# A change to a kernel

A Trainium2 kernel in raw Bass. Each change is traced through the code before it is run; then its result is given, and at the end why.

## The inputs

From the reference program:

~~~python
D_MODEL = 1024
BATCH = 1
SEQ = 256
DEPTH = 1
D_MIX = D_MODEL
HEAD_DIM = 64
G_WIDTH = D_MIX // 4
R_WIDTH = 3 * D_MIX // 8
M_WIDTH = D_MIX - G_WIDTH - R_WIDTH
G_HEADS = G_WIDTH // HEAD_DIM
R_HEADS = R_WIDTH // HEAD_DIM
M_HEADS = M_WIDTH // HEAD_DIM
CHUNK = 128
W_LORA = 64
A_LORA = 64
G_LORA = 128
CONV_K = 3
G_PROJ = 2 * G_WIDTH
R_PROJ = 3 * R_WIDTH + W_LORA + A_LORA + G_LORA
M_PROJ = 4 * M_WIDTH + 4 * M_HEADS
P_IN = G_PROJ + R_PROJ + M_PROJ
N_EXPERTS = 32
TOP_K = 4
D_FF = D_MODEL
SWIGLU_LIMIT = 7.0
SWIGLU_ALPHA = 1.702
MOE_BLOCK = 256
LN_EPS = 1e-5
RWKV_GN_EPS = 64e-5
DEEPNORM_ALPHA = (2 * DEPTH) ** 0.25
DEEPNORM_BETA = (8 * DEPTH) ** -0.25
kernel_name = 'hybrid_gmlp_rwkv7_mlstm_moe_encoder'
~~~

The reference program's inputs, by name, type and shape:

~~~text
x: float32 [1, 256, 1024]
w_in: float32 [1, 1024, 3480]
gmlp_ln_g: float32 [1, 256]
gmlp_ln_b: float32 [1, 256]
gmlp_ws: float32 [1, 4, 128, 128]
gmlp_bs: float32 [1, 4, 128]
rwkv_mu: float32 [1, 2, 1408]
rwkv_w0: float32 [1, 2, 384]
rwkv_w2: float32 [1, 2, 64, 384]
rwkv_a0: float32 [1, 2, 384]
rwkv_a2: float32 [1, 2, 64, 384]
rwkv_g2: float32 [1, 128, 384]
rwkv_k_k: float32 [1, 384]
rwkv_k_a: float32 [1, 384]
rwkv_r_k: float32 [1, 6, 64]
rwkv_ln_g: float32 [1, 384]
rwkv_ln_b: float32 [1, 384]
mlstm_conv_w: float32 [1, 3, 768]
mlstm_conv_b: float32 [1, 768]
mlstm_gate_b: float32 [1, 24]
mlstm_ln_g: float32 [1, 384]
w_out: float32 [1, 1024, 1024]
ln1_g: float32 [1, 1024]
ln1_b: float32 [1, 1024]
router_w: float32 [1, 1024, 32]
router_b: float32 [1, 32]
exp_w1: float32 [1, 32, 1024, 2048]
exp_b1: float32 [1, 32, 2048]
exp_w2: float32 [1, 32, 1024, 1024]
exp_b2: float32 [1, 32, 1024]
ln2_g: float32 [1, 1024]
ln2_b: float32 [1, 1024]
~~~

## The kernel

This version passes the check below. Parts that the changes do not touch are left out, as marked.

~~~python
import numpy as np
import concourse.bass as bass
from concourse import mybir
from contextlib import ExitStack
P = 128
D = 1024
S = 256
KD = D // P
NCH = S // P
HD = 64
RH = 6
RW = RH * HD
NP = RH // 2
GW = 256
NE = 32
# ... lines 16 to 32 left out
ALPHA = 2.0 ** 0.25
# ... lines 34 to 53 left out
        before = (row < col) if d == 0 else (row > col)
# ... lines 55 to 82 left out
OUT_ORDER = ((0, 1), (5, 6), (2, 3), (7, 4))
TOK_TILES = [(p, c) for p in "FGH" for c in range(NCH)]
def encoder_kernel(nc, t, out, dbg=None):
# ... lines 86 to 91 left out
    with ctx:
# ... lines 93 to 98 left out
        bank = [ctx.enter_context(nc.psum_tensor(f"bank{i}", [P, 512], f32)) for i in range(8)]
# ... lines 100 to 122 left out
        def pview(b, o, *shape):
            n = int(np.prod(shape))
            a = bank[b][:, o:o + n]
            names = "abcd"[:len(shape)]
            if len(shape) == 1:
                return a
            return a.rearrange(f"p ({' '.join(names)}) -> p {' '.join(names)}",
                               **{k: v for k, v in zip(names[1:], shape[1:])})
# ... lines 131 to 133 left out
        x_tok = view(carve(2048), NCH, D)
        o_xT = carve(2048)
        xT = view(o_xT, KD, S)
# ... lines 137 to 163 left out
        top[0] = o_even + SLOT + KD * NE + NE + 2 * KD - NP * S
# ... lines 165 to 226 left out
        wout = [rview(h, 0, KD, 512) for h in range(2)]
        top[0] = o_even + SLOT
        assert o_cst == o_xT + SLOT
        LN_GAP = 2 * F - (2 * KD * NE + KD * NE + NE + 2 * KD + 2 * NE + D)
        rw = view(carve(KD * NE), KD, NE)
        rb = view(carve(NE), NE)
        lncol = view(carve(2 * KD), 2, KD)
        rwg = view(carve(2 * KD * NE), 2, KD, NE)
# ... lines 235 to 239 left out
        mr = view(carve(NCH * 8), NCH, 8)
        mlg = view(carve(NCH * NE), NCH, NE)
        mcum = view(carve(NCH * NE), NCH, NE)
        msk = view(carve(NCH * NE), NCH, NE)
        gates = view(carve(NCH * NE), NCH, NE)
        al_id = view(carve(P), P)
        o_fixed = o_even + SLOT
        assert top[0] <= o_fixed + 4 * D
        top[0] = o_fixed + 5 * D
        fixed_w1 = view(o_fixed, 2, 2 * F)
        fixed_w2 = view(o_fixed + 4 * D, 1, D)
        posm = view(carve(NCH * (NE * MAXPASS + 1)), NCH, NE * MAXPASS + 1)
        gatex = view(carve(NCH * (NE * MAXPASS + 1)), NCH, NE * MAXPASS + 1)
        small = view(carve(32), 32)
        bias = view(carve(F), F)
        lnraw = kst[:, C_TRI0:C_TRI0 + P]
        hot = view(carve(NE * MAXPASS + 1), NE * MAXPASS + 1)
        sel = view(carve(NCH * SLOTS), NCH, SLOTS)
        esel = view(carve(SLOTS), SLOTS)
        all_gT = (kst[:, C_ONES:C_ONES + P], hot[:, 0:P])
        gsel = view(carve(NCH * P), NCH, P)
        o_xs = carve(512)
        xs = view(o_xs, 4, P)
        ur = view(o_xs, 512)
        gT = view(carve(S), S)
        hr = view(carve(512), 512)
        sg = xsr = view(carve(512), 512)
        o_hT = carve(512)
# ... lines 268 to 273 stand in the diff
        BUF = ((False, o_even), (True, 4), (True, 5), (True, 2), (True, 3), (False, POOLN - 2 * SLOT), (False, o_cst),
               (True, 0), (True, 1), (False, o_xT))
        def buffer(b, *shape):
            in_ring, o = BUF[b]
            return rview(o, 0, *shape) if in_ring else view(o, *shape)
        w1b = [buffer(b, 2, 2 * F) for b in range(NBUF)]
        w2b = [buffer(b, 4, D) for b in range(NBUF)]
        lne = buffer(5, 2, 2, D)[:, 0]
        read_order = [(e, q) for e in range(NE - 2) for q in range(6)]
        read_order += [(e, q) for e in (NE - 2, NE - 1) for q in range(4)]
        read_order += [(e, q) for e in (NE - 2, NE - 1) for q in (4, 5)]
        stream = [r for r in read_order if r not in ((FIXED_E, 0), KEPT)]
        nth = {r: n for n, r in enumerate(stream)}
        assert len(stream) == NBUF * LOADS
        ident = kst[:, C_ID:C_ID + P]
        tri0 = kst[:, C_TRI0:C_TRI0 + P]
        ones = kst[:, C_ONES:C_ONES + P]
        iota = kst[:, C_IOTA:C_IOTA + P]
        def scan_const(o, n):
            return cst[:, o - NKEEP:o - NKEEP + n]
        bones = scan_const(C_BONE, P)
        hsel = scan_const(C_HSEL, 2)
        def mask_nq(d):
            return scan_const(C_MASK2 + 3 * P * d, 256)
        def mask_mp(d):
            return scan_const(C_MASK2 + 3 * P * d + P, 256)
        def tri(d, inclusive):
            return scan_const(C_MASK2 + 3 * P * d + P * inclusive, P)
# ... lines 302 to 340 left out
        s_y = sem("residual_sum_ready")
# ... lines 342 to 401 left out
        s_mix = sem("out_proj_done")
        s_x1 = sem("x1_ready")
        s_x1t = sem("residual_sum_transposed")
        s_x1e = sem("residual_sumT_evacuated")
        s_lg = sem("logits_done")
# ... lines 407 to 472 left out
        def _(sp):
            def load_piece(p):
                _, n, slot = PIECES[p]
                sp.dma_start(rview(slot, 0, KD * n), t["w_in_" + p]).then_inc(s_piece[p], 16)
            x_T = t["x_T"].rearrange("p (k s) -> p k s", k=KD)
            sp.dma_start(xT[:, 0:4], x_T[:, 0:4]).then_inc(s_xT[0], 16)
            _, n, slot = PIECES["C"]
            sp.dma_start(rview(slot, 0, KD * P), t["w_in_C"][:, 0:KD * P]).then_inc(s_first, 16)
            sp.dma_start(xT[:, 4:8], x_T[:, 4:8]).then_inc(s_xT[1], 16)
            sp.dma_start(rview(slot, KD * P, KD * (n - P)), t["w_in_C"][:, KD * P:]).then_inc(s_piece["C"], 16)
# ... lines 483 to 488 left out
            sp.dma_start(x_tok, x_d).then_inc(s_late, 16)
# ... lines 490 to 499 left out
            sp.dma_start(wout[0], w_out[:, :, 0:512]).then_inc(s_wout, 16)
            sp.wait_ge(s_proj, NT + 6)
            sp.dma_start(wout[1], w_out[:, :, 512:1024]).then_inc(s_wout, 16)
# ... lines 503 to 545 left out
                        load(loop_from + j, FIRST + g * GROUP + (NBUF + j) // 6, (NBUF + j) % 6)
                for n in range(loop_from + per * rounds, len(stream)):
                    written_out(n)
            sp.wait_ge(s_ops, NP)
            load(0, 0, 0)
            sp.dma_start(rw, t["router_w"][0].rearrange("(k p) e -> p k e", p=P)).then_inc(s_rw, 16)
            sp.dma_start(rb, row_bc(t["router_b"][0])).then_inc(s_rw, 16)
            sp.dma_start(lncol, t["ln1_cols"].rearrange("p (a k) -> p a k", a=2)).then_inc(s_rw, 16)
            sp.wait_ge(s_grow, 2)
            sp.dma_start(rows_d, row1[0:RH].rearrange("p d t -> p (d t)")).then_inc(s_mrow, 16)
            sp.wait_ge(s_mrow, 16)
            row = rows_d[1:RH].rearrange("h n -> (h n)")
            sp.dma_start(rowb[:, 1:RH].rearrange("p h d t -> p (h d t)"), row_bc(row)).then_inc(s_mb[1], 16)
            sp.wait_ge(s_o, NP - 1)
            load(1, 0, 1)
            sp.wait_ge(s_arg, RH)
            load(2, 0, 2)
            sp.wait_ge(s_o, NP)
            load(3, 0, 3)
            sp.wait_ge(s_ot, NP)
            load(4, 0, 4)
            sp.wait_ge(s_grp, 7)
            sp.dma_start(lnr, ln_rows[:, 0:2]).then_inc(s_late, 16)
            for g in range(2):
                sp.dma_start(bias[NE * g:NE * g + NE], t["exp_b1"][0][:, F * g:F * g + F]).then_inc(s_bias, 16)
            for g in (2, 3):
                sp.dma_start(bias[NE * g:NE * g + NE], t["exp_b2"][0]).then_inc(s_bias, 16)
            load(5, 0, 5)
# ... lines 574 to 582 stand in the diff
            sp.dma_start(fixed_w1[:, 0:1], ew1[FIXED_E][0][:, 0:1]).then_inc(s_fixed, 16)
            sp.wait_ge(s_x1, NCH)
            sp.dma_start(w1b[9][:, 1], ew1[1][3][:, 1]).then_inc(s_buf[9], 16)
            sp.wait_ge(s_rexp, 1)
            sp.wait_ge(s_moe, 2)
            sp.wait_ge(s_gath, 1)
            sp.dma_start(fixed_w1[:, 1:2], ew1[FIXED_E][0][:, 1:2]).then_inc(s_fixed, 16)
            sp.wait_ge(s_pos, 1)
            rows4 = t["ln_rows"][0, 2 * D:4 * D].rearrange("(a q n) -> a q n", a=4, q=4)
            for i in range(4):
                sp.dma_start(lnraw[32 * i:32 * i + 4], rows4[i]).then_inc(s_late2, 16)
            weight_stream(0, 1)
            npass = sp.value_load(npass_i[0:1, 0:1], min_val=1, max_val=MAXPASS)
            with sp.If(npass > 1):
                with sp.Fori(1, npass) as p:
                    sp.wait_ge(s_w2, p * (2 * NE))
                    for n in range(NBUF):
                        load(n, *stream[n])
                    weight_stream(p * NE, p * 2 + 1)
            for n in range(4):
                if n < 3:
                    sp.wait_ge(s_fin, n + 1)
                else:
                    sp.wait_ge(s_finp, 1)
                c, cols = n // 2, slice(512 * (n % 2), 512 * (n % 2) + 512)
                sp.dma_start(out_d[:, c, cols], x_tok[:, c, cols]).then_inc(s_out, 16)
            sp.wait_ge(s_out, 16 * 4)
        @block.scalar
        def _(act):
# ... lines 612 to 619 left out
            def base_of(i):
# ... lines 621 to 624 left out
                if i < NR:
# ... lines 626 to 629 left out
                    A(base[:, i % 2], bank[i % 4][:, 0:S], ACT.Copy, scale=own[:, m:m + 1]).then_inc(s_base, 1)
# ... lines 631 to 663 left out
            A(vtok[:, 0], bank[4][:, 0:RW], ACT.Copy)
            A(vtok[:, 1], bank[5][:, 0:RW], ACT.Copy).then_inc(s_vev, 1)
# ... lines 666 to 668 left out
            A(gate_r[:, 0], bank[6][:, 0:RW], ACT.Copy)
            A(gate_r[:, 1], bank[7][:, 0:RW], ACT.Copy).then_inc(s_vev, 1)
# ... lines 671 to 678 left out
            def key_scales(pt):
# ... lines 680 to 682 left out
                A(b["rrk"], rT[:, pt], ACT.Copy, scale=par("rk", pt))
                A(b["kka"], kT[:, pt], ACT.Copy, scale=par("ka", pt)).then_inc(s_ksc, 1)
# ... lines 685 to 691 left out
            def token_values(j):
                act.wait_ge(s_proj, NT + j + 1)
                A(mv[:, j, :, 0:HD], bank[(NT + j) % 4][:, 0:RW].rearrange("p (h e) -> p h e", h=RH),
                  ACT.Copy).then_inc(s_base, 1)
            def out_gates(j):
# ... lines 697 to 699 left out
                A(gt[:, j - 2], b[:, RW:RW + 24], ACT.Copy).then_inc(s_base, 1)
# ... lines 701 to 737 left out
            def turned_in(pt, n, d):
                act.wait_ge(s_xn, 2 * NL * pt + 2 * n + d + 1)
                y = pview(1 + 4 * d, 0, 4, P)
                if n < NL - 1:
                    A(by_late(ym[:, d], d, n + 1), split(y, d, n + 1), ACT.Copy).then_inc(s_xup, 1)
                else:
                    A(ym[:, d], y, ACT.Copy).then_inc(s_xup, 1)
            def identities():
                for d in range(2):
                    A(ym[:, d], ident.unsqueeze(1).broadcast_to([P, 4, P]), ACT.Copy).then_inc(s_yid, 1)
            act.wait_ge(s_ops, NP - 1)
            identities()
            for pt in range(NP):
                for n in range(1, NL):
# ... lines 752 to 754 left out
                    for d in range(2):
                        act.wait_ge(s_tt, 12 * pt + 2 * n + d - 1)
                        A(tT[:, d], pview(4 * d + 2, 0, 2, P), ACT.Copy).then_inc(s_tev, 1)
                        if n == 2:
                            A(bktok[:, d], pview(4 * d + 2, 256, 2, P), ACT.Copy).then_inc(s_bkev, 1)
# ... lines 760 to 772 left out
                for step in range(2):
                    for d in range(2):
                        c = d if step == 0 else 1 - d
                        act.wait_ge(s_w, 4 * pt + 2 * step + d + 1)
                        A(wbuf[:, d, c::2], pview(4 * d, 0, 2, HD), ACT.Copy).then_inc(s_wev, 1)
                    if step == 0:
                        factors(2 * pt + 1)
                    for d in range(2):
                        c = d if step == 0 else 1 - d
                        act.wait_ge(s_u, 4 * pt + 2 * step + d + 1)
                        A(ubuf[:, d, c::2], pview(4 * d + 2, 256, 4, HD)[:, c::2], ACT.Copy).then_inc(s_uev, 1)
                    if step == 0:
                        for d in range(2):
                            act.wait_ge(s_h, 2 * pt + d + 1)
                            for h in range(2):
                                hp = slice(HD * h, HD * h + HD)
                                last = A(hst[hp, d, hp], bank[4 * d][hp, 0:HD], ACT.Copy, scale=gam[hp, pt, d:d + 1])
                            last.then_inc(s_hev, 1)
                act.wait_ge(s_o, pt + 1)
                A(oT, pview(3, 0, NCH, P), ACT.Copy).then_inc(s_oTe, 1)
                if pt < NP - 1:
                    identities()
            for g in range(3):
                act.wait_ge(s_gT, g + 1)
                A(xT[:, 2 * g:2 * g + 2, :], pview(g, 0, 2, S), ACT.Copy).then_inc(s_gTe, 1)
            inv_root("m")
            inv_root("r")
            act.wait_ge(s_gT, 4)
            A(xT[:, 6:8, :], pview(3, 0, 2, S), ACT.Copy).then_inc(s_gTe, 1)
            def wide_root(n):
                act.wait_ge(s_var2, n)
                v = mvar[:, (n - 1) % 2, 1:2]
                achain[0] += 1
                A(v, v, ACT.Ln).then_inc(s_ach, 1)
                act.wait_ge(s_ach, achain[0])
# ... lines 808 to 818 stand in the diff
                last = A(gates[:, c], lg[:, c], ACT.Exp, bias=small[:, c:c + 1])
            last.then_inc(s_rexp, 1)
            nc.scalar.preload_act_table_set("sigmoid_and_others")
            act.wait_ge(s_moe, 1)
            def gate_sigmoid(it):
                act.wait_ge(s_hg, it + 1)
                A(sg, hr, ACT.Sigmoid, scale=1.702).then_inc(s_hs, 1)
            def token_rows(it, older=None):
                act.wait_ge(s_gath, it + 1)
                if older is not None:
                    act.wait_ge(s_hm, older * 2 + 2)
                for h in range(2):
                    A(xsr[:, 256 * h:256 * h + 256], bank[7][:, 256 * h:256 * h + 256], ACT.Copy).then_inc(s_xsr, 1)
            def gate_turned(it, b):
                act.wait_ge(s_gts, it + 1)
                A(gT, bank[b][:, 0:S], ACT.Copy).then_inc(s_gtev, 1)
            def all_gates_turned(p):
                act.wait_ge(s_gpt, p + 1)
                for c in range(NCH):
                    last = A(all_gT[c][2 * NE:], bank[7][2 * NE:, P * c:P * c + P], ACT.Copy, scale=small[2 * NE:, 13:14])
                last.then_inc(s_gpe, 1)
            def hidden_turned(it, dst, b):
                act.wait_ge(s_htr, it + 1)
                A(dst, pview(b, 0, 4, P), ACT.Copy).then_inc(s_htev, 1)
            def tokens(it, after=None):
                act.wait_ge(s_gtr2, it + 1)
                if after is not None:
                    act.wait_ge(s_ht, after + 1)
                for h in range(2):
                    A(xs[:, 2 * h:2 * h + 2], pview(6, 256 * h, 2, P), ACT.Copy).then_inc(s_xs, 1)
            def expert_out(it, b):
                act.wait_ge(s_w2, it * 2 + 2)
                A(ysb, bank[b][:, :], ACT.Copy).then_inc(s_yev, 1)
# ... lines 852 to 878 left out
            for c in range(NCH):
                act.wait_ge(s_var2, NCH + c + 1)
                v = mvar[:, c, 1:2]
                if c:
                    A(small[:, 23:24], mvar[:, c, 0:1], ACT.Copy, scale=-1.0).then_inc(s_ach, 1)
# ... lines 884 to 887 left out
                if c == 0:
                    act.wait_ge(s_spr, 1)
                    for i in range(2):
                        A(lne[:, 0, 512 * i:512 * i + 512], bank[4 + i][:, :], ACT.Copy).then_inc(s_spe, 1)
            act.wait_ge(s_std2, 2 * NCH)
            achain[0] += 1
            A(small[:, 23:24], small[:, 23:24], ACT.Copy, scale=mvar[:, 1, 1:2]).then_inc(s_ach, 1)
            act.wait_ge(s_ach, achain[0])
            A(x_tok[:, 1, 512:1024], bank[3][:, :], ACT.Identity, bias=small[:, 23:24],
              scale=mvar[:, 1, 1:2]).then_inc(s_cen, 1)
            act.wait_ge(s_spr, 2)
            A(lne[:, 1, 512:1024], bank[7][:, :], ACT.Copy).then_inc(s_spe, 1)
        @block.tensor
        def _(pe):
            mm = nc.tensor.matmul
            tr = nc.tensor.transpose
# ... lines 904 to 914 left out
            def t_tile(i):
# ... lines 916 to 922 left out
                w = rview(PIECES[p][2], KD * col, KD, P)
                for k in range(KD):
                    if i == 0 and k == 4:
                        pe.wait_ge(s_xT[1], 16)
                    last = mm(bank[i % 4][:, 0:S], w[:, k], xT[:, k], start=(k == 0), stop=(k == KD - 1))
                last.then_inc(s_proj, 1)
            def tok_tile(j):
# ... lines 930 to 933 left out
                w = rview(PIECES[p][2], 0, KD, n)
                for k in range(KD):
                    last = mm(bank[(NT + j) % 4][:, 0:n], xT[:, k, P * c:P * c + P], w[:, k, :],
                              start=(k == 0), stop=(k == KD - 1))
# ... lines 938 to 967 left out
            for c in range(NCH):
                for pt in range(NP):
                    last = tr(bank[4 + c][:, P * pt:P * pt + P], vT[:, pt, P * c:P * c + P], ident)
# ... lines 971 to 982 left out
            for k in range(4):
                for c in range(NCH):
                    last = tr(bank[4 + k // 2][0:RH, S * (k % 2) + P * c:S * (k % 2) + P * c + P],
                              gt[:, c, RH * k:RH * k + RH], ident)
# ... lines 987 to 1007 left out
            def weigh(h):
# ... lines 1009 to 1012 left out
                nd = pview(7, 0, 2, NCH, 65)
# ... lines 1014 to 1019 left out
            def gate_cols():
                pe.wait_ge(s_grow, 2)
                for kind, r in ((0, row3), (1, row0)):
                    for d in range(2):
                        for c in range(NCH):
                            i = 12 * (2 * kind + d) + RH * c
                            tr(bank[7][:, i:i + RH], r[0:RH, d, P * c:P * c + P], ident[0:RH, 0:RH])
            def scans_turned(pt, b):
# ... lines 1028 to 1030 left out
                for c in range(NCH):
                    last = tr(bank[b][:, P * c:P * c + P], oT[:, c], ident)
# ... lines 1033 to 1046 left out
            for pt in range(NP):
# ... lines 1048 to 1060 left out
                def key_products(d):
# ... lines 1062 to 1065 left out
                    for c in range(NCH):
                        for h in range(2):
                            hp = slice(HD * h, HD * h + HD)
                            last = mm(pview(key_bank(pt, d, h), 0, 2, 256)[:, c], kt[hp, d, c],
# ... lines 1070 to 1072 left out
                def neighbours(d):
                    pe.wait_ge(s_prev, 4 * pt + 2 * d + 2)
                    for j in range(4):
                        last = mm(pview(4 * d + 1, 0, 4, P)[:, j], ym[:, d, j], ident, is_transpose=True, start=(j == 0),
                                  stop=False, skip_group_check=True)
                    last.then_inc(s_xn, 1)
                def cross(n, d):
                    pe.wait_ge(s_me, 12 * pt + 2 * n + d - 1)
                    for jj in range(2):
                        last = mm(pview(4 * d, 0, 2, P)[:, jj], m_early[(n - 1) % 4][:, d, jj],
                                  y_late(d)[:, 2 * jj:2 * jj + 2], start=True, stop=True)
                    last.then_inc(s_a, 1)
                def turn_early(n, d):
                    for jj in range(2):
                        last = tr(pview(4 * d + 2, 0, 2, P)[:, jj], y_early(d)[:, jj], ident)
                    last.then_inc(s_tt, 1)
                def update(n, d):
                    pe.wait_ge(s_g, 12 * pt + 2 * n + d - 1)
                    pe.wait_ge(s_tev, 12 * pt + 2 * n + d - 1)
                    for jj in range(2):
                        last = mm(part(pview(4 * d + 1, 2 * P * jj, 2, P), n, 1 - d), tT[:, d, jj], gm[:, d, jj],
# ... lines 1094 to 1103 left out
                for n in range(1, NL):
                    for d in range(2):
# ... lines 1106 to 1109 left out
                        if n == 2:
                            tr(pview(4 * d + 2, 0, 4, P)[:, 2], bt[:, d, d], ident)
                            tr(pview(4 * d + 2, 0, 4, P)[:, 3], kt[:, d, d], ident)
# ... lines 1113 to 1117 left out
                    if n == 1 and pt == NP - 1:
                        pe.wait_ge(s_gv, 1)
                        pe.wait_ge(s_nqe, 4 * pt + 4)
                        for g in range(4):
                            last = mm(pview(3, P * g, NCH, HD), wsT[:, g], gel[:, :, GW + HD * g:GW + HD * g + HD],
# ... lines 1123 to 1140 left out
                for step in range(2):
# ... lines 1142 to 1154 left out
                    for d in range(2):
# ... lines 1156 to 1159 left out
                        for h in range(2):
                            j = 2 * h + c
                            last = mm(pview(4 * d + 2, 256, 4, HD)[:, j], ym[:, d, j], wbuf[:, d, j], start=True, stop=True)
# ... lines 1163 to 1168 left out
                                mm(bank[4 * d][hp, 0:HD], bktok[:, d, 0, hp], ubuf[:, d, 2 * h + d], start=True, stop=False)
                                last = mm(bank[4 * d][hp, 0:HD], bktok[:, d, 1, hp], v_of(d, h), start=False, stop=True)
                            last.then_inc(s_h, 1)
                        scores(2 * pt + 1)
                pe.wait_ge(s_uev, 4 * pt + 4)
                pe.wait_ge(s_pt, 2 * pt + 2)
                for c in range(NCH):
                    for d in range(2):
                        for h in range(2):
                            j = 2 * h + c
                            mm(bank[3][HD * h:HD * h + HD, P * c:P * c + P], ubuf[:, d, j], mp[:, d, 0, j],
                               start=(d == 0), stop=False)
                        for h in range(2):
                            j = 2 * h + c
                            mm(bank[3][HD * h:HD * h + HD, P * c:P * c + P], v_of(c, h), nqT[:, d, j, P:2 * P],
                               start=False, stop=False)
                    last = mm(bank[3][:, P * c:P * c + P], hst[:, 1 - c], ar[:, 1 - c, c, 1], start=False, stop=True)
                last.then_inc(s_o, 1)
            def turn_group(g):
                pe.wait_ge(s_grp, 7 if g == 3 else 5)
                for n, k in enumerate(OUT_ORDER[g]):
                    for c in range(NCH):
                        last = tr(pview(g, 0, 2, S)[:, n, P * c:P * c + P], grp[:, c, P * k:P * k + P], ident)
                last.then_inc(s_gT, 1)
            def out_proj(c, hf, ks):
                for k in ks:
                    last = mm(bank[4 + 2 * c + hf][:, :], xT[:, k, P * c:P * c + P],
# ... lines 1196 to 1201 stand in the diff
                    last = tr(pview(n, 0, 4, P)[:, k], x_tok[:, c, P * (4 * q + k):P * (4 * q + k + 1)], ident)
                last.then_inc(s_x1t, 1)
            def logits(c, q):
                pe.wait_ge(s_x1e, 2 * c + q + 1)
                for k in range(4 * q, 4 * q + 4):
                    last = mm(bank[4 + c][:, 0:NE], xT[:, k, P * c:P * c + P], rwg[:, 0, k], start=(k == 0),
                              stop=(k == KD - 1))
                if q:
                    last.then_inc(s_lg, 1)
            def residual(c, halves=range(2)):
                pe.wait_ge(s_x1, c + 1)
                for hf in halves:
                    mm(bank[2 * c + hf][:, :], al_id, x_tok[:, c, 512 * hf:512 * hf + 512], start=True, stop=False,
                       skip_group_check=True)
            pe.wait_ge(s_wout, 32)
            weigh(2 * NP - 1)
            scans_turned(NP - 1, 6)
            for g in range(3):
                turn_group(g)
            pe.wait_ge(s_gTe, 3)
            for hf in range(2):
                out_proj(0, hf, range(6))
            turn_group(3)
            pe.wait_ge(s_rws, 1)
            mm(bank[2][:, 0:2 * NE], ones, rsum.rearrange("p a e -> p (a e)"), start=True, stop=True).then_inc(s_rwb, 1)
            out_proj(1, 0, range(2))
            pe.wait_ge(s_gTe, 4)
            for hf in range(2):
                out_proj(0, hf, (6, 7))
            out_proj(1, 0, range(2, KD))
            pe.wait_ge(s_y, 2)
# ... lines 1233 to 1252 stand in the diff
            mm(place, tri0, msk[:, 0], start=True, stop=True)
            mm(base_of_c1, ones, msk[:, 0], start=True, stop=False)
            mm(total, ones, msk[:, 0], start=True, stop=False)
            residual(0, (1,))
            mm(bank[3][:, :], al_id, x_tok[:, 0, 512:1024], start=True, stop=True)
            pe.wait_ge(s_msk, 2)
            mm(base_of_c1, tri0, msk[:, 1], start=False, stop=True)
            mm(total, ones, msk[:, 1], start=False, stop=True).then_inc(s_pos, 1)
            def gather_rows():
                for c in range(NCH):
                    for hf in range(2):
                        last = mm(bank[7][SLOTS * hf:SLOTS * hf + SLOTS, :], sel[:, c], x_tok[:, c, 512 * hf:512 * hf + 512],
                                  start=(c == 0), stop=(c == NCH - 1))
                last.then_inc(s_gath, 1)
            def gather_turn(n):
                pe.wait_ge(s_xsr, n * 2 - 1)
                for j in range(4):
                    if j == 2:
                        pe.wait_ge(s_xsr, n * 2)
                    o = 256 * (j // 2) + j % 2
                    last = tr(pview(6, 0, 4, P)[:, j], xsr[:, o:o + 255:2], ident)
                last.then_inc(s_gtr2, 1)
            def combine(c, stop, done=None, last_to=None):
                for hf in range(2):
                    hp = slice(SLOTS * hf, SLOTS * hf + SLOTS)
                    last = mm(bank[2 * c + hf][:, :], gT[hp, P * c:P * c + P], ysb[hp, :], start=False, stop=stop,
                              skip_group_check=True)
# ... lines 1280 to 1290 left out
            def first_layer(it, loaded, half_used=False, gates_of=None):
                for q in range(4):
# ... lines 1293 to 1296 left out
                    for n, (g, k) in enumerate(order):
                        lhs = xs[:, k % 4, SLOTS * (k // 4):SLOTS * (k // 4) + SLOTS]
                        for hf in range(2):
                            hp = slice(SLOTS * hf, SLOTS * hf + SLOTS)
                            o = F * g + 512 * hf
                            last = mm(bank[4 + g][hp, :], lhs, row(k % 2)[:, o:o + 512], start=False,
                                      stop=(k == KD - 1), skip_group_check=(k < 2))
# ... lines 1304 to 1314 left out
            def w2_row(k, hidden, b, w):
                for hf in range(2):
                    last = mm(bank[b][SLOTS * hf:SLOTS * hf + SLOTS, :],
                              hidden[:, k % 4, SLOTS * (k // 4):SLOTS * (k // 4) + SLOTS],
                              w[:, 512 * hf:512 * hf + 512], start=(k == 0), stop=(k == KD - 1))
# ... lines 1320 to 1332 left out
            def turn_gates(it, b):
                pe.wait_ge(s_gsel, it + 1)
                for c in range(NCH):
                    last = tr(bank[b][:, P * c:P * c + P], gsel[:, c], ident)
                last.then_inc(s_gts, 1)
            def turn_hidden(it, b):
                pe.wait_ge(s_ht, it + 1)
                for j in range(4):
                    last = tr(pview(b, 0, 4, P)[:, j], hr[:, j:j + 509:4], ident)
# ... lines 1342 to 1346 left out
            def turn_all_gates():
                pe.wait_ge(s_moe, 2)
                for c in range(NCH):
                    for g in (2, 3):
                        last = mm(bank[7][NE * g:NE * g + NE, P * c:P * c + P], gatex[:, c, 0:NE], ident, start=True, stop=True)
# ... lines 1352 to 1456 left out
            for half in range(2):
                for j in range(4):
                    for i in (2 * half, 2 * half + 1):
                        r = slice(32 * i, 32 * i + 4)
                        one_row = ident[r, 32 * i + j:32 * i + j + 1].broadcast_to([4, P])
# ... lines 1462 to 1464 left out
        def _(pool):
# ... lines 1466 to 1495 left out
            xe = x_tok[:, 1, 512:1024]
# ... lines 1497 to 1500 left out
            nc.gpsimd.tensor_tensor(xe, xe, lne[:, 1, 512:1024], ALU.add).then_inc(s_finp, 1)
        @block.vector
        def _(dve):
# ... lines 1504 to 1506 left out
            def link(ins):
                steps[0] += 1
                ins.then_inc(s_dch, 1)
                dve.wait_ge(s_dch, steps[0])
            def norm_mean(which, a, w):
                mean = stat[which][0][:, 0:a.shape[1]]
                link(V.tensor_reduce(mean, a, X, ALU.add))
                link(V.tensor_scalar(mean, mean, 1.0 / w, None, ALU.mult))
                link(V.tensor_tensor(a, a, spread(mean, w), ALU.subtract))
            def norm_var(which, a, tmp, w, eps):
                var = stat[which][1][:, 0:a.shape[1]]
                link(V.tensor_tensor(tmp, a, a, ALU.mult))
                link(V.tensor_reduce(var, tmp, X, ALU.add))
                V.tensor_scalar(var, var, 1.0 / w, eps, ALU.mult, ALU.add).then_inc(s_var, 1)
# ... lines 1521 to 1531 left out
            V.tensor_scalar(own, own, 1.0, None, ALU.add).then_inc(s_own, 1)
            def shifted(i):
# ... lines 1534 to 1543 left out
                link(V.scalar_tensor_tensor(b[:, 1:S], src[:, 0:S - 1], prev, b[:, 1:S], ALU.mult, ALU.add))
                V.scalar_tensor_tensor(dst[:, 0:S - 1], src[:, 1:S], nxt, b[:, 0:S - 1], ALU.mult, ALU.add)
# ... lines 1546 to 1563 left out
            def prep_scan(pt):
                srel = prep_[pt]["srel"]
                dve.wait_ge(s_sig, pt + 1)
                for d in range(2):
                    for c in range(NCH):
# ... lines 1569 to 1572 left out
                        last = V.tensor_tensor_scan(o, ones, i, 0.0, ALU.mult, ALU.add)
                link(last)
            def prep_relative(pt):
# ... lines 1576 to 1579 left out
                V.tensor_tensor(gam[:, pt], sref[:, :, 0], sref[:, :, 1], ALU.add)
# ... lines 1581 to 1583 left out
            def prep_keys(pt):
                b = prep_[pt]
                dve.wait_ge(s_ksc, pt + 1)
                link(V.scalar_tensor_tensor(b["tmpk"], icl[pt], -1.0, wide(b["kka"], 2), ALU.add, ALU.mult))
                link(V.tensor_tensor(b["kdir"], b["tmpk"], wide(kT[:, pt], 2), ALU.add))
                link(V.tensor_tensor(b["kds"], b["kdir"][:, 0], b["kdir"][:, 1], ALU.add))
# ... lines 1590 to 1624 left out
            for d in range(2):
                V.tensor_scalar(r3[:, d], bank[4][0:RH, S * d:S * d + S], gbias[0:RH, d:d + 1], None, ALU.add)
                last = V.tensor_scalar(r0[:, d], bank[5][0:RH, S * d:S * d + S], gbias[0:RH, 2 + d:3 + d], None, ALU.add)
            link(last)
            V.scalar_tensor_tensor(r1, r0, -1.0, r0, ALU.mult, ALU.max).then_inc(s_grow, 1)
            def gate_sums():
                dve.wait_ge(s_gact, 1)
                link(V.scalar_tensor_tensor(r0, r0, 0.0, r1, ALU.min, ALU.subtract))
                for d in range(2):
# ... lines 1634 to 1637 left out
                    last = V.tensor_tensor_scan(b, on, a, 0.0, ALU.mult, ALU.add)
                link(last)
            def gate_maxima():
# ... lines 1641 to 1647 left out
                V.tensor_tensor(r0, r1, r2, ALU.add).then_inc(s_grow, 1)
            gv = gel[:, :, GW:2 * GW]
            def gmlp_out():
                dve.wait_ge(s_gmix, 1)
                for g in range(4):
                    last = V.scalar_tensor_tensor(grp[:, :, HD * g:HD * g + HD], pview(3, P * g, NCH, HD), par("bs", g),
                                                  gel[:, :, HD * g:HD * g + HD], ALU.add, ALU.mult)
                group_done(last)
            def args(h):
# ... lines 1657 to 1659 left out
                for d, col, sc, t0, n in ((0, 0, 0, 0, S), (0, S, 1, P, P), (1, 0, 0, 0, P), (1, P, 1, 0, S)):
                    last = V.tensor_scalar(ebuf[:, d, col:col + n], rowb[:, h, d, t0:t0 + n],
                                           gcolm[:, d, sc, h:h + 1], 0.0, ALU.add, ALU.max)
# ... lines 1663 to 1671 left out
            def divide(h):
# ... lines 1673 to 1675 left out
                nd = pview(7, 0, 2, NCH, 65)
# ... lines 1677 to 1682 left out
                V.tensor_tensor(hm[:, :, h % 2], ntmp[:, 0], ntmp[:, 1], ALU.add).then_inc(s_hn, 1)
                dve.wait_ge(s_hn, h + 1)
            groups = [0]
            def group_done(ins):
                groups[0] += 1
                ins.then_inc(s_grp, 1)
            def scans_out(pt, b):
                dve.wait_ge(s_ot, pt + 1)
                V.tensor_copy(orw, pview(b, 0, NCH, 2, HD)).then_inc(s_oev, 1)
# ... lines 1692 to 1697 left out
            def rwkv_out(pt):
                o2 = orw.rearrange("p c h e -> p c (h e)")
                link(V.tensor_tensor(o2, o2, rows("rg", pt), ALU.mult))
                link(V.tensor_tensor(o2, o2, rows("rb", pt), ALU.add))
                link(V.tensor_tensor(sq, vtok[:, :, P * pt:P * pt + P].rearrange("p c (h e) -> p c h e", h=2),
                                     spread(bsum[:, :, 2 * pt:2 * pt + 2], HD), ALU.mult))
                link(V.tensor_tensor(o2, o2, sq.rearrange("p (c h) e -> p c (h e)", c=NCH), ALU.add))
# ... lines 1705 to 1708 left out
            for pt in range(NP):
                def masked(d, n):
                    dve.wait_ge(s_a, 12 * pt + 2 * n + d - 1)
                    V.tensor_tensor(gm[:, d], pview(4 * d, 0, 2, P), wide(gmask(n), 2), ALU.mult).then_inc(s_g, 1)
                def key_products(d, h):
                    dve.wait_ge(s_nqf, 4 * pt + 2 * d + h + 1)
                    V.tensor_tensor(nqT[:, d, 2 * h:2 * h + 2], pview(key_bank(pt, d, h), 0, 2, 256),
                                    wide(mask_nq(d), 2), ALU.mult).then_inc(s_nqe, 1)
                for d in range(2):
                    near = scan_const(C_X1 + P * d, P).bitcast(i32)
                    dve.wait_ge(s_yid, 2 * pt + d + 1)
                    for h in range(2):
                        dve.wait_ge(s_prod, 4 * pt + 2 * d + h + 1)
                        V.copy_predicated(ym[:, d, 2 * h:2 * h + 2], wide(near, 2), pview(4 * d + h, 0, 2, 2, P)[:, :, 1])
                    for h in range(2):
                        V.tensor_tensor(mp[:, d, :, 2 * h:2 * h + 2].rearrange("p a c s -> p c a s"), pview(4 * d + h, 0, 2, 2, P),
# ... lines 1725 to 1734 left out
                for n in range(1, NL):
# ... lines 1736 to 1748 left out
                    if n == (3 if pt else 2):
                        dve.wait_ge(s_bs, pt + 1)
                        if pt == 0:
                            V.tensor_copy(emt, pview(7, 24, 2, NCH, RH)).then_inc(s_gcol, 1)
                            V.tensor_scalar(gcolm, pview(7, 0, 2, NCH, RH), -1.0, None, ALU.mult).then_inc(s_gcol, 1)
                            dve.wait_ge(s_gcol, 2)
                        V.tensor_copy(bsum[:, :, 2 * pt:2 * pt + 2], pview(7, 64, NCH, 2)).then_inc(s_bev, 1)
# ... lines 1756 to 1774 left out
                if pt:
                    mlstm_out(pt - 1)
                    dve.wait_ge(s_grp, groups[0])
                else:
                    link(V.tensor_tensor(gv, gv, wide(lnb[:, 0:GW], 2), ALU.mult))
                    V.tensor_tensor(gv, gv, wide(lnb[:, GW:2 * GW], 2), ALU.add).then_inc(s_gv, 1)
                divide(2 * pt)
                weights(2 * pt + 1)
                if pt:
                    rwkv_out(pt - 1)
                    dve.wait_ge(s_grp, groups[0])
            divide(2 * NP - 1)
            norm_mean("m", flat(hm), HD)
            norm_var("m", flat(hm), sq, HD, LN_EPS)
            scans_out(NP - 1, 6)
            norm_mean("r", flat(orw), HD)
            norm_b("m", flat(hm), HD)
            norm_var("r", flat(orw), sq, HD, GN_EPS)
            mlstm_out(NP - 1)
            norm_b("r", flat(orw), HD)
            rwkv_out(NP - 1)
            def half(a, c, hf):
                return a[:, c, 512 * hf:512 * hf + 512]
            V.memset(mr, BIG)
            dve.wait_ge(s_rw, 48)
            for i in range(2):
                last = V.tensor_tensor(rwg[:, i], rw, spread(lncol[:, i], NE), ALU.mult)
            link(last)
            for i in range(2):
                last = V.tensor_reduce(rsum[:, i], rwg[:, i].rearrange("p k e -> p e k"), X, ALU.add)
            last.then_inc(s_rws, 1)
            V.tensor_scalar(al_id, ident, ALPHA, None, ALU.mult).then_inc(s_al, 1)
            V.memset(small[:, 20:21], LN_EPS).then_inc(s_al, 1)
            link(V.memset(hot[0:2 * NE], 0.0))
            for i in range(MAXPASS):
                for g in range(2):
                    gp = slice(NE * g, NE * g + NE)
                    last = V.tensor_copy(hot[gp, NE * i:NE * i + NE], ident[gp, gp])
            link(last)
            V.tensor_scalar(esel[0:2 * NE], ones[0:2 * NE, 0:SLOTS], hot[0:2 * NE, 0:1], None, ALU.mult).then_inc(s_esel, 1)
            def residual_sum(c, hf):
# ... lines 1816 to 1826 stand in the diff
                                                  lnr[:, 0, 512 * hf:512 * hf + 512], ALU.subtract, ALU.mult)
# ... lines 1828 to 1834 stand in the diff
                dve.wait_ge(s_lg, c + 1)
                link(V.scalar_tensor_tensor(lg[:, c], rrow[:, 0], mvar[:, c, 0:1], bank[4 + c][:, 0:NE], ALU.mult, ALU.add))
                link(V.scalar_tensor_tensor(lg[:, c], lg[:, c], mvar[:, c, 1:2], rrow[:, 1], ALU.mult, ALU.add))
                link(V.max(mx[:, c], lg[:, c]))
                link(V.tensor_copy(mr[:, c, 0:TOPK], mx[:, c, 0:TOPK]))
                link(V.match_replace(mlg[:, c], mr[:, c], lg[:, c], -BIG))
                V.tensor_tensor(msk[:, c], mlg[:, c], lg[:, c], ALU.not_equal).then_inc(s_msk, 1)
                V.tensor_scalar(small[:, c:c + 1], mx[:, c, 0:1], -1.0, None, ALU.mult).then_inc(s_rexp_in, 1)
            dve.wait_ge(s_late, 32)
            for hf in range(2):
                residual_sum(0, hf)
            for hf in range(2):
                sum_stats(0, hf)
            centred(0)
            dve.wait_ge(s_rwb, 1)
            V.tensor_scalar(rrow[:, 0], bank[2][:, 0:NE], -1.0, None, ALU.mult)
# ... lines 1851 to 1861 stand in the diff
            dve.wait_ge(s_pos, 1)
            dve.wait_ge(s_msk, NCH)
            link(V.tensor_reduce(small[:, 12:13], bank[4][:, 0:NE], X, ALU.max))
            link(V.tensor_scalar(small[:, 16:16 + MAXPASS], iota[:, 0:SLOTS:SLOTS // MAXPASS], float(MAXPASS),
                                 small[:, 12:13], ALU.mult, ALU.is_lt))
            link(V.tensor_reduce(small[:, 12:13], small[:, 16:16 + MAXPASS], X, ALU.add))
            V.tensor_scalar(npass_i[:, :], small[:, 12:13], 0.0, None, ALU.add).then_inc(s_moe, 1)
            link(V.scalar_tensor_tensor(mcum, pview(6, 0, NCH, NE), 1.0, msk, ALU.add, ALU.mult))
            for i in range(MAXPASS):
                last = V.tensor_scalar(posm[:, :, NE * i:NE * i + NE], mcum, -1.0 - SLOTS * i, None, ALU.add)
                if i == 0:
                    link(last)
                    for c in range(NCH):
                        last = V.tensor_scalar(sel[:, c], iota[:, 0:SLOTS], posm[:, c, 0:1], None, ALU.is_equal)
                    last.then_inc(s_sel, 1)
            V.reciprocal(small[:, 13:14], small[:, 12:13])
            dve.wait_ge(s_rexp, 1)
            link(V.tensor_tensor(gates, gates, msk, ALU.mult))
            link(V.tensor_reduce(small[:, 8:10], gates, X, ALU.add))
            link(V.reciprocal(small[:, 8:10], small[:, 8:10]))
            link(V.tensor_tensor(gates, gates, spread(small[:, 8:10], NE), ALU.mult))
            for i in range(MAXPASS):
                V.tensor_copy(gatex[:, :, NE * i:NE * i + NE], gates)
            V.memset(posm[:, :, NE * MAXPASS:], -1.0)
            link(V.memset(gatex[:, :, NE * MAXPASS:], 0.0))
            nc.vector.sem_inc(s_moe, 1)
            dve.wait_ge(s_moe, 2)
            npass = dve.value_load(npass_i[0:1, 0:1], min_val=1, max_val=MAXPASS)
            with dve.Fori(0, npass) as p:
                with dve.Fori(0, NE) as e:
# ... lines 1892 to 1905 left out
                    V.tensor_scalar(hr, bank[4][:, :], 7.0, None, ALU.min).then_inc(s_hg, 1)
# ... lines 1907 to 1909 left out
                    V.tensor_tensor(hr, hr, sg, ALU.mult).then_inc(s_hm, 1)
                    dve.wait_ge(s_hm, it * 2 + 2)
                    V.scalar_tensor_tensor(hr, ur, 1.0, hr, ALU.add, ALU.mult).then_inc(s_ht, 1)
            halves = [(c, hf) for c in range(NCH) for hf in range(2)]
            for n, (c, hf) in enumerate(halves):
                dve.wait_ge(s_all, npass * 4 + n)
                last = V.bn_stats(bns[:, c, hf], bank[n][:, :])
                if hf:
                    link(last)
                    V.bn_aggr(mvar[:, c], bns[:, c].rearrange("p a b -> p (a b)")).then_inc(s_var2, 1)
            def centred_half(n):
# ... lines 1921 to 1924 left out
                V.scalar_tensor_tensor(x_tok[:, c, cols], bank[n][:, :], mvar[:, c, 0:1], lne[:, 0, cols], ALU.subtract,
                                       ALU.mult).then_inc(s_dch, 1)
                return steps[0]
            def scaled_half(n, centred_at):
# ... lines 1929 to 1934 left out
                V.scalar_tensor_tensor(x_tok[:, c, cols], x_tok[:, c, cols], mvar[:, c, 1:2], bank[6 + n % 2][:, :], ALU.mult,
                                       ALU.add).then_inc(s_fin, 1)
# ... lines 1937 to 1944 left out
def kernel(**inputs):
# ... lines 1946 to 1959 left out
    laid("x_T", given("x")[0].T.reshape(KD, P, S).transpose(1, 0, 2).reshape(P, KD * S))
    w_in = given("w_in")[0].reshape(KD, P, PIN)
    for p, (c0, n, _) in PIECES.items():
        w = w_in[:, :, c0:c0 + n]
        if p in "CABDE":
            w = w.reshape(KD, P, n // P, P).transpose(1, 2, 0, 3)
        else:
            w = w.transpose(1, 0, 2)
        laid("w_in_" + p, w.reshape(P, KD * n))
# ... lines 1969 to 1976 left out
    g, b = (np.asarray(inputs[n]).reshape(KD, P).T for n in ("ln1_g", "ln1_b"))
    arrays["in_ln1_cols"] = np.ascontiguousarray(np.concatenate([g, b], axis=1))
    t["ln1_cols"] = nc.dram_tensor("in_ln1_cols", (P, 2 * KD), f32, kind="ExternalInput").ap()
# ... lines 1980 to 1989 left out
~~~

## The check

Each version is built for the chip and then run in the instruction-level simulator with its race detector on. The run must end, and the outputs must be finite and agree with the reference within bounds. A version can fail by a data race, a semaphore race, a deadlock, NaN or inf, wrong values, a read of memory that it has not written, or a refusal by the build. The simulator fills memory that was never written with NaN and refuses most reads of bytes that still belong to an earlier tile.

## Change 1, to the kernel above

~~~diff
--- before.py
+++ after.py
@@ -268,6 +268,7 @@
         hT, ysb = view(o_hT, 4, P), view(o_hT, 512)
         bns = view(carve(2 * NCH * 6), NCH, 2, 6)
         mvar = view(carve(4), NCH, 2)
+        bns_c1 = hr[:, 0:24].rearrange("p (a b) -> p a b", a=4)
         assert top[0] + 2 * SLOT <= POOLN and mix_top <= POOLN - SLOT
         o_kept = POOLN - SLOT
         kept_w1 = view(o_kept, 2, 2 * F)
@@ -574,9 +575,9 @@
             load(6, 1, 0)
             sp.dma_start(fixed_w2, ew2[FIXED_E][1][:, 3:4]).then_inc(s_fixed, 16)
             for h in range(2):
-                sp.wait_ge(s_mix, 3 + h)
+                sp.wait_ge(s_mix, 3 + 2 * h)
                 load(7 + h, 1, 1 + h)
-            sp.wait_ge(s_x1e, 2 * NCH)
+            sp.wait_ge(s_x1e, 5)
             sp.wait_ge(s_lg, NCH)
             sp.dma_start(w1b[9][:, 0], ew1[1][3][:, 0]).then_inc(s_fixed, 16)
             sp.wait_ge(s_msk, NCH)
@@ -808,11 +809,14 @@
                 A(v, v, ACT.Exp, scale=-0.5).then_inc(s_std2, 1)
             def turned_back(n):
                 act.wait_ge(s_x1t, n + 1)
-                c, q = n // 2, n % 2
-                A(xT[:, 4 * q:4 * q + 4, P * c:P * c + P], pview(n, 0, 4, P), ACT.Copy).then_inc(s_x1e, 1)
+                q = n % 2
+                A(xT[:, 4 * q:4 * q + 4, 0:P], pview(n, 0, 4, P), ACT.Copy).then_inc(s_x1e, 1)
             wide_root(1)
-            for n in range(4):
+            for n in range(3):
                 turned_back(n)
+            for qt in range(2):
+                act.wait_ge(s_x1t, 4 + qt)
+                A(xT[:, 4 + 2 * qt:6 + 2 * qt, 0:P], pview((3, 1)[qt], 0, 2, P), ACT.Copy).then_inc(s_x1e, 1)
             wide_root(2)
             for c in range(NCH):
                 act.wait_ge(s_rexp_in, c + 1)
@@ -1196,6 +1200,23 @@
                               wout[hf][:, OUT_ORDER[k // 2][k % 2]], start=(k == 0), stop=(k == KD - 1))
                 if k == KD - 1:
                     last.then_inc(s_mix, 1)
+            def out_proj_quarter(qt, ks):
+                for k in ks:
+                    last = mm(bank[7 - qt][:, 0:S], xT[:, k, P:2 * P],
+                              wout[1][:, OUT_ORDER[k // 2][k % 2], S * qt:S * qt + S], start=(k == 0), stop=(k == KD - 1))
+                if k == KD - 1:
+                    last.then_inc(s_mix, 1)
+            def turn_quarter(qt):
+                for k in range(2):
+                    o = 512 + S * qt + P * k
+                    last = tr(pview((3, 1)[qt], 0, 2, P)[:, k], x_tok[:, 1, o:o + P], ident)
+                last.then_inc(s_x1t, 1)
+            def logits_of_c1(ks, copies):
+                pe.wait_ge(s_x1e, copies)
+                for k in ks:
+                    last = mm(bank[5][:, 0:NE], xT[:, k, 0:P], rwg[:, 0, k], start=(k == 0), stop=(k == KD - 1))
+                if k == KD - 1:
+                    last.then_inc(s_lg, 1)
             def turn_sum(n):
                 c, q = n // 2, n % 2
                 for k in range(4):
@@ -1233,20 +1254,24 @@
             turn_sum(0)
             turn_sum(1)
             pe.wait_ge(s_oev, NP)
-            out_proj(1, 1, range(4))
+            out_proj_quarter(0, range(6))
             logits(0, 0)
             logits(0, 1)
-            out_proj(1, 1, (4, 5))
+            out_proj_quarter(0, (6, 7))
             pe.wait_ge(s_y, 3)
             pe.wait_ge(s_rwr, 1)
             turn_sum(2)
-            out_proj(1, 1, (6, 7))
-            logits(1, 0)
+            out_proj_quarter(1, range(3))
             pe.wait_ge(s_y, 4)
-            turn_sum(3)
+            turn_quarter(0)
+            out_proj_quarter(1, range(3, KD))
+            logits_of_c1(range(3), 3)
+            pe.wait_ge(s_y, 5)
+            turn_quarter(1)
+            logits_of_c1(range(3, 6), 4)
+            logits_of_c1((6, 7), 5)
             pe.wait_ge(s_al, 1)
             residual(0, (0,))
-            logits(1, 1)
             place, base_of_c1 = (bank[6][:, NE * i:NE * i + NE] for i in range(2))
             total = bank[4][:, 0:NE]
             pe.wait_ge(s_msk, 1)
@@ -1816,11 +1841,21 @@
                 dve.wait_ge(s_mix, 2 * c + hf + 1)
                 V.scalar_tensor_tensor(half(x_tok, c, hf), half(x_tok, c, hf), ALPHA, bank[4 + 2 * c + hf][:, :],
                                        ALU.mult, ALU.add).then_inc(s_y, 1)
+            def quarter(qt):
+                return x_tok[:, 1, 512 + S * qt:512 + S * qt + S]
+            def residual_quarter(qt):
+                dve.wait_ge(s_mix, 4 + qt)
+                V.scalar_tensor_tensor(quarter(qt), quarter(qt), ALPHA, bank[7 - qt][:, 0:S],
+                                       ALU.mult, ALU.add).then_inc(s_y, 1)
+            def quarter_stats(n):
+                dve.wait_ge(s_y, 3 + max(0, n - 1))
+                link(V.bn_stats(bns_c1[:, n], x_tok[:, 1, S * n:S * n + S]))
             def sum_stats(c, hf):
                 dve.wait_ge(s_y, 2 * c + hf + 1)
                 link(V.bn_stats(bns[:, c, hf], half(x_tok, c, hf)))
             def centred(c):
-                link(V.bn_aggr(mvar[:, c], bns[:, c].rearrange("p a b -> p (a b)")))
+                groups = bns_c1 if c else bns[:, 0]
+                link(V.bn_aggr(mvar[:, c], groups.rearrange("p a b -> p (a b)")))
                 V.tensor_scalar(mvar[:, c, 1:2], mvar[:, c, 1:2], LN_EPS, None, ALU.add).then_inc(s_var2, 1)
                 for hf in range(2):
                     last = V.scalar_tensor_tensor(half(grp, c, hf), half(x_tok, c, hf), mvar[:, c, 0:1],
@@ -1828,7 +1863,7 @@
                 link(last)
                 dve.wait_ge(s_std2, c + 1)
             def scaled(c):
-                dve.wait_ge(s_x1t, 2 * c + 2)
+                dve.wait_ge(s_x1t, 3 * c + 2)
                 V.scalar_tensor_tensor(x_tok[:, c], grp[:, c], mvar[:, c, 1:2], lnr[:, 1], ALU.mult,
                                        ALU.add).then_inc(s_x1, 1)
             def choose(c):
@@ -1851,11 +1886,13 @@
             link(V.tensor_tensor(rrow[:, 1], bank[2][:, NE:2 * NE], rb, ALU.add))
             nc.vector.sem_inc(s_rwr, 1)
             residual_sum(1, 0)
-            sum_stats(1, 0)
+            for n in range(2):
+                quarter_stats(n)
             scaled(0)
             choose(0)
-            residual_sum(1, 1)
-            sum_stats(1, 1)
+            for qt in range(2):
+                residual_quarter(qt)
+                quarter_stats(2 + qt)
             centred(1)
             choose(1)
             scaled(1)
~~~

### Trace

1. The diff, hunk by hunk.
- Views: `bns_c1` aliases the first 24 words of `hr`.
- SP: `load(7+h)` waits for `s_mix` 3 and 5 (was 3 and 4). The load into `w1b[9][:, 0]` waits for `s_x1e` 5 (was 4).
- ACT: `turned_back` always writes `xT[:, .., 0:P]`. It runs for n=0..2, then two quarter copies come from banks 3 and 1.
- PE helpers: `out_proj_quarter` (bank 7, then 6), `turn_quarter` (banks 3, 1), `logits_of_c1` (bank 5).
- PE body: a new order, with waits for `s_y` 3, 4 and 5.
- DVE helpers: `residual_quarter`, `quarter_stats`. `centred(1)` aggregates `bns_c1`. `scaled` waits for `s_x1t` 3c+2.
- DVE body: stats 0 and 1 after `residual_sum(1, 0)`, then two quarters.

2. Counts of `s_mix`. PE increments it at `out_proj(0,0)`, `out_proj(0,1)`, `out_proj(1,0)`, quarter 0 and quarter 1: 1 to 5. `residual_quarter` waits for `4 + qt`, so 4 and 5, the right products. SP's buffers 7 and 8 are ring slots 0 and 1, which are `wout[0]` and `wout[1]`. The last read of `wout[0]` is `out_proj(1, 0, range(2, KD))`, count 3. The last read of `wout[1]` is quarter 1 with k=7, count 5. Both loads come after the last reader; a leftover 4 would have raced.

3. Counts of `s_y`: `residual_sum(0,0)`=1, `(0,1)`=2, `(1,0)`=3, quarter 0=4, quarter 1=5. `quarter_stats(n)` waits for 3+max(0,n-1): 3, 3, 4, 5. Its columns 256n..256n+255 belong to half 0 for n=0,1 and to the quarters for n=2,3. `turn_sum(2)` follows the wait for 3, `turn_quarter(0)` the wait for 4 and `turn_quarter(1)` the wait for 5, so each transposes finished sums.

4. Counts of `s_x1t`: turn 0, 1, 2, then quarters: 1 to 5. ACT waits for 1, 2, 3, then `4 + qt` = 4, 5. `scaled(0)` waits for 2. `scaled(1)` waits for 5, so `x_tok[:, 1]` is overwritten only after its last transpose.

5. Can the reuse of `xT[:, :, 0:P]` for token half 1 destroy operands? Take three groups of readers. `out_proj(0, ..)` ends before `turn_sum(0)` on PE. `logits(0,0)` and `logits(0,1)` stand before `turn_sum(2)`, whose increment (3) gates the first overwrite of k 0..3; the overwrites of k 4..7 wait for 4 and 5. The Trainium skill's TensorE page states that matmuls start and complete in program order, so the increment covers the earlier logits. The quarter projections read `xT[:, k, P:2 * P]`, which no copy now writes. No conflict remains.

6. Are the logits operands present? `logits_of_c1(range(3), 3)` reads k 0..2, from copy 3. `(range(3,6), 4)` reads k=3 (copy 3) and k=4,5 (copy 4, `xT[:, 4:6]`). `((6,7), 5)` reads copy 5, `xT[:, 6:8]`. `start` is true only at k=0 and `s_lg` rises at k=7. The matmuls in between go to banks 1, 3 and 6, so bank 5's group keeps its written-bits.

7. PSUM banks one by one.
- Bank 7: quarter 0 starts after `pe.wait_ge(s_oev, NP)`, at the place of the old half. DVE reads it at `s_mix` 4 while PE moves to banks 2 and 6.
- Bank 6: it held `out_proj(1,0)`, read by DVE for `s_y` 3. Quarter 1 starts after `pe.wait_ge(s_y, 3)`. DVE's read of quarter 1 ends with `s_y` 5, which PE waits for before `place` is written there.
- Bank 5: the old result was read for `s_y` 2, long before.
- Bank 3: ACT read it for `s_gTe` 4, on which PE waited. ACT's new read is copy 4. The later `mm(bank[3]..)` comes after the wait for `s_x1e` 5.
- Bank 1: `turned_back(1)` is copy 2, waited for in `logits(0,1)`. ACT's second read is copy 5, waited for before `residual(0, (1,))` writes bank 1.
- Bank 2: `s_rwr` still precedes `turn_sum(2)`.
- Bank 4: `total` comes after `s_msk` 1, which follows `choose(0)`'s read.
In no case do two engines meet in one bank.

8. Split accumulation. Quarter 0 runs k 0..5, then logits in bank 4, then k 6,7 in bank 7. Quarter 1 runs k 0..2, a transpose into bank 3, then k 3..7. Each has one `start`, and nothing else writes its bank between. The slice `S*qt:S*qt+S` of 512 is 0:256, then 256:512, matching `x_tok` columns 512+256qt.

9. Is there a cycle? DVE: `residual_sum(1,0)` needs mix 3, given before PE waits for `s_y` 2. `scaled(0)` needs x1t 2 and std2 1. `choose(0)` needs lg 1, given after ACT's copy 2. PE gives mix 4 before waiting for `s_y` 3, then waits for 4, which DVE gives after `choose(0)`. PE then gives mix 5 and waits for x1e 3, already on its way, and for `s_y` 5, which needs only mix 5. x1t 5 releases ACT's copy 5, then `wide_root(2)`, which needs `s_var2` 2 from `centred(1)`; that needs only stats. Lg 2 needs copy 5 alone. `residual(0, (0,))` needs `s_x1` 1, given before `choose(0)`. SP's changed waits are on these only. Every wait has a producer that does not depend on it.

10. `load(w1b[9][:, 0])` covers the 2048 words of `xT`. It waits for x1e 5 and lg 2; lg 2 follows all PE readers, the quarter projections included. The release is sufficient.

11. Statistics. `bns_c1` is [P,4,6]; each `bn_stats` covers 256 elements and writes 6 words, then `bn_aggr` takes 24 words. Equal counts give the same mean and variance as two groups of 512. Each `link` waits before the next reader.

12. Does `hr` hold something live then? Its first printed later writer is the expert loop on DVE, long after. Among SP's printed loads, buffer 5 and the kept slot lie above `top[0]` by the assert `top[0] + 2 * SLOT <= POOLN`; `bias` and `fixed_w2` are separate carves below. `grp` and `lnr` are live, and their carve lines are left out. However, `w1b[9][:, 1]`, the 2048 words after `xT`, is loaded only after `s_x1` reaches 2, exactly when `scaled(1)` has finished reading the 2048-word `grp`. That suggests `grp` sits there. Mixer buffers beneath `hr` should be dead: DVE has passed mix 3, behind `s_grp` 7 and `s_gTe` 4. This is an inference, and the one open point.

13. New names: `quarter` and the helpers are defined before use; `groups` inside `centred` is local and leaves the outer list alone. Operands are SBUF and PSUM fp32, with one PSUM input per DVE instruction.

14. Weighing. No printed line yields a fault. The riskiest new access is the overwrite of `xT[:, .., 0:P]` by copies 3 to 5, closed by `act.wait_ge(s_x1t, n + 1)` together with PE program order. The residue is the hidden placement under `hr`. The forecast is a pass.

Verdict before the run: it passes the check (chance of passing: 88 in 100).

### Result

The version passed the check. It also gave the right result on a Trainium2 chip.

## Why change 1 passed

A near version failed with a data race:

~~~text
RaceCondition: Single-core race (core 0)
WRITE(pool) without proper synchronization with prior op READ(pool) which is PE instruction #814, but this WRITE is only synchronized with PE instructions through #813.
Prior Instruction I-3112 :  PE Matmult out=[dt.float32@bank6_set:[[512, 128], [1, 256]]] in=[dt.float32@ring_set+4352:[[24576, 128], [1, 256]], dt.float32@pool_set+2688:[[32652, 128], [1, 128]]] start_tensor_calc=True stop_tensor_calc=False tile_size=(128, 128) tile_position=(0, 0) 
[cut]
~~~

From that version to this one:

~~~diff
--- before.py
+++ after.py
@@ -810,6 +810,6 @@
             def turned_back(n):
                 act.wait_ge(s_x1t, n + 1)
-                c, q = n // 2, n % 2
-                A(xT[:, 4 * q:4 * q + 4, P * c:P * c + P], pview(n, 0, 4, P), ACT.Copy).then_inc(s_x1e, 1)
+                q = n % 2
+                A(xT[:, 4 * q:4 * q + 4, 0:P], pview(n, 0, 4, P), ACT.Copy).then_inc(s_x1e, 1)
             wide_root(1)
             for n in range(3):
@@ -817,5 +817,5 @@
             for qt in range(2):
                 act.wait_ge(s_x1t, 4 + qt)
-                A(xT[:, 4 + 2 * qt:6 + 2 * qt, P:2 * P], pview((3, 1)[qt], 0, 2, P), ACT.Copy).then_inc(s_x1e, 1)
+                A(xT[:, 4 + 2 * qt:6 + 2 * qt, 0:P], pview((3, 1)[qt], 0, 2, P), ACT.Copy).then_inc(s_x1e, 1)
             wide_root(2)
             for c in range(NCH):
@@ -1215,5 +1215,5 @@
                 pe.wait_ge(s_x1e, copies)
                 for k in ks:
-                    last = mm(bank[5][:, 0:NE], xT[:, k, P:2 * P], rwg[:, 0, k], start=(k == 0), stop=(k == KD - 1))
+                    last = mm(bank[5][:, 0:NE], xT[:, k, 0:P], rwg[:, 0, k], start=(k == 0), stop=(k == KD - 1))
                 if k == KD - 1:
                     last.then_inc(s_lg, 1)
~~~

The riskiest point is ACT copying transposed sums into `xT` while PE still projects. PE gives `s_x1t` 3 after `turn_sum(2)` and goes straight into `out_proj_quarter(1, range(3))`, which reads `xT[:, k, P:2 * P]`. `turned_back(2)` waits only for that 3. It is safe because the copies now write `xT[:, .., 0:P]`. That half's last readers, `logits(0, 0)` and `logits(0, 1)`, precede `turn_sum(2)` in PE's program order, so the wait covers them. `logits_of_c1` reads the same half.

In the near version, `turned_back(2)` wrote `P * c:P * c + P` with c = 1, which is `P:2 * P`. The message's matmul writes 256 columns of bank 6 with start true, so it is `out_proj_quarter(1, ..)` at k = 0. Its 128-column pool operand is the stationary `xT[:, 0, P:2 * P]`. The WRITE is synchronised only through PE #813, likely the last transpose of `turn_sum(2)`, and the reader is #814. The message does not name the writer; `turned_back(2)` is likely.

The rule comes from the message and the code: a wait on an increment that a matmul or transpose carries covers PE instructions up to that one. The skill's TensorE page adds that matmuls complete in program order.

The trace in hindsight. The forecast was right. Step 5 decided it: the quarter projections read a half "which no copy now writes".

Step 6 is false in "The matmuls in between go to banks 1, 3 and 6": bank 5's group starts in `logits_of_c1(range(3), 3)`, after the writes to banks 3 and 6, and only `turn_quarter(1)`, into bank 1, falls inside it. Its conclusion stands.

Step 12 is false in "`bias` and `fixed_w2` are separate carves below": `fixed_w2` is `view(o_fixed + 4 * D, 1, D)`, inside space reserved by `top[0] = o_fixed + 5 * D`. It still lies below `hr`.

Step 14 is false in that copies 3 to 5 are "closed by `act.wait_ge(s_x1t, n + 1)`": only copy 3 has it; copies 4 and 5 wait for `4 + qt`. The near version had these waits too, so the column range `0:P` is what closes the race.

Step 12's places for `grp` and the buffers under `hr` rested on left-out lines. The passing run and the right result on a chip settle that doubt for this version.

To carry over. When a projection is split so that a transpose's increment falls before its last matmuls, check that the copy released by that increment writes no columns of the operand that those later matmuls still read.
